# A change to a kernel

A Trainium2 kernel in Tile for eight cores. Each change is traced through the code before it is run; then its result is given, and at the end why.

## The inputs

From the reference program:

~~~python
D_MODEL = 1024
BATCH = 1
SEQ = 256
DEPTH = 2
CHUNK = 64
N_MIXERS = 2
NORM_EPS = 1e-6
ATTN_HEADS = 16
ATTN_KV_HEADS = 4
ATTN_HEAD_DIM = 64
ATTN_GROUP = ATTN_HEADS // ATTN_KV_HEADS
ATTN_WINDOW = 128
WINDOW_CHUNKS = ATTN_WINDOW // CHUNK
ROPE_THETA = 10000.0
ATTN_IN_DIM = (ATTN_HEADS + 2 * ATTN_KV_HEADS) * ATTN_HEAD_DIM
HGRN_HEADS = 8
HGRN_KEY_DIM = D_MODEL // HGRN_HEADS
HGRN_VAL_DIM = D_MODEL // HGRN_HEADS
HGRN_IN_DIM = 4 * D_MODEL
PEER_HEADS = 8
PEER_N_KEYS = 128
PEER_N_EXPERTS = PEER_N_KEYS * PEER_N_KEYS
PEER_TOPK = 16
PEER_QUERY_DIM = 256
PEER_HALF = PEER_QUERY_DIM // 2
PEER_BLOCK = 128
N_ATTN_LAYERS = (DEPTH + N_MIXERS - 1) // N_MIXERS
N_HGRN_LAYERS = DEPTH // N_MIXERS
kernel_name = "hybrid_swa_hgrn2_peer_trunk"
_drawn_inputs = setup_float32
def setup_float32(seed: int = 0) -> dict:
    key = jax.random.key(0)
    ks = jax.random.split(key, 16)
    f32 = jnp.float32
    nrm = lambda k, shape, scale: jax.random.normal(k, shape, f32) * scale
    return {
        'x': nrm(ks[0], (BATCH, SEQ, D_MODEL), 1.0),
        'mixer_norm': 1.0 + nrm(ks[1], (DEPTH, D_MODEL), 0.01),
        'attn_w_in': nrm(ks[2], (N_ATTN_LAYERS, D_MODEL, ATTN_IN_DIM), D_MODEL ** -0.5),
        'attn_sinks': nrm(ks[3], (N_ATTN_LAYERS, ATTN_HEADS), 0.5),
        'attn_w_out': nrm(ks[4], (N_ATTN_LAYERS, ATTN_HEADS * ATTN_HEAD_DIM, D_MODEL), (ATTN_HEADS * ATTN_HEAD_DIM) ** -0.5),
        'hgrn_w_in': nrm(ks[5], (N_HGRN_LAYERS, D_MODEL, HGRN_IN_DIM), D_MODEL ** -0.5),
        'hgrn_lb_raw': nrm(ks[6], (N_HGRN_LAYERS, HGRN_HEADS * HGRN_KEY_DIM), 0.5),
        'hgrn_out_norm': 1.0 + nrm(ks[7], (N_HGRN_LAYERS, HGRN_VAL_DIM), 0.01),
        'hgrn_w_out': nrm(ks[8], (N_HGRN_LAYERS, D_MODEL, D_MODEL), D_MODEL ** -0.5),
        'ffn_norm': 1.0 + nrm(ks[9], (DEPTH, D_MODEL), 0.01),
        'peer_w_q': nrm(ks[10], (DEPTH, D_MODEL, PEER_HEADS * PEER_QUERY_DIM), D_MODEL ** -0.5),
        'peer_sub_keys': nrm(ks[11], (DEPTH, PEER_HEADS, 2, PEER_N_KEYS, PEER_HALF), PEER_HALF ** -0.5),
        'peer_u': nrm(ks[12], (DEPTH, PEER_N_EXPERTS, D_MODEL), D_MODEL ** -0.5),
        'peer_v': nrm(ks[13], (DEPTH, PEER_N_EXPERTS, D_MODEL), D_MODEL ** -0.5),
        'final_norm': 1.0 + nrm(ks[14], (D_MODEL,), 0.01),
    }
def setup_float32(seed=0):
    import zlib
    import numpy as np
    out = dict(_drawn_inputs(seed))
    spreads = {}
    factors = {'mixer_norm': 6.552,
     'attn_sinks': 8.0,
     'hgrn_out_norm': 42.442,
     'ffn_norm': 25.16,
     'peer_sub_keys': 2.669,
     'peer_u': 2.932,
     'final_norm': 33.047}
    for name, (base, spread) in spreads.items():
        noise = np.random.default_rng([zlib.crc32(name.encode()), seed]).standard_normal(out[name].shape)
        drawn = base * np.exp(spread * noise) if base else spread * noise
        out[name] = __import__('jax').numpy.asarray(drawn.astype(out[name].dtype))
    for name, factor in factors.items():
        out[name] = (out[name] * factor).astype(out[name].dtype)
    return out
def setup_inputs():
    return {k: jnp.asarray(v).astype(jnp.bfloat16) for k, v in setup_float32(0).items()}
~~~

## The kernel

This version passes the check below.

~~~python
import numpy as np
import ml_dtypes
from concourse import mybir
import concourse.bass as bass
BF = mybir.dt.bfloat16
F32 = mybir.dt.float32
U16 = mybir.dt.uint16
U32 = mybir.dt.uint32
AF = mybir.ActivationFunctionType
OP = mybir.AluOpType
AX = mybir.AxisListType
RG = [list(range(8))]
NEG = -1.0e30
LNEXP = "natural_log_exp_and_others"
GELU = "gelu_and_others"
def input_shard_spec():
    e = ("core_a", "core_b", "hbm")
    return {"peer_u": (None, e, None), "peer_v": (None, e, None)}
def _tables():
    p = np.arange(128)
    bf = ml_dtypes.bfloat16
    ident = np.eye(128)
    iota = np.broadcast_to(np.arange(128)[None, :], (128, 128))
    grid = np.broadcast_to(np.repeat(np.arange(16), 16)[None, :], (128, 256))
    stack = (p[:, None] % 32 == np.arange(32)[None, :]).astype(np.float64)
    blk = (p[:, None] // 32 == np.arange(4)[None, :]).astype(np.float64)
    ones = np.ones((128, 128))
    cb = np.concatenate([ident, iota, grid, stack, blk, ones], 1).astype(bf)
    pos = np.arange(256, dtype=np.float64)
    inv = 10000.0 ** (-np.arange(0, 64, 2, dtype=np.float64) / 64)
    ang = (pos.astype(np.float32)[:, None] * inv.astype(np.float32)[None, :]).astype(np.float64)
    cos = np.concatenate([np.cos(ang), np.cos(ang)], 1).reshape(2, 128, 64).transpose(1, 0, 2).reshape(128, 128)
    sin = np.concatenate([-np.sin(ang), np.sin(ang)], 1).reshape(2, 128, 64).transpose(1, 0, 2).reshape(128, 128)
    cf = np.concatenate([ident, cos, sin], 1).astype(np.float32)
    s = p[:, None]
    t = p[None, :]
    m = []
    for l in range(7):
        m.append(((s >> (l + 1)) == (t >> (l + 1))) & (((s >> l) & 1) == 0) & (((t >> l) & 1) == 1))
    m.append(s == t)
    cm = np.stack(m, 1).reshape(128, 8 * 128).astype(np.uint16)
    d = []
    for l in range(7):
        n = 1 << l
        same = (s >> (l + 1)) == (t >> (l + 1))
        first = ((t >> l) & 1) == 0
        mid = (t >> (l + 1) << (l + 1)) + n
        d.append(same & np.where(first, (s > t) & (s < mid), (s >= mid) & (s <= t)))
    cd = np.stack(d + [s > t, d[6], s <= t], 1).reshape(128, 10 * 128).astype(bf)
    return np.ascontiguousarray(cb), np.ascontiguousarray(cf), np.ascontiguousarray(cm), np.ascontiguousarray(cd)
def kernel(tc, ins, outs):
    nc = tc.nc
    out = outs[0]
    pid = nc.partition_id()
    V, S, G, T, Y = nc.vector, nc.scalar, nc.gpsimd, nc.tensor, nc.sync
    cbn, cfn, cmn, cdn = _tables()
    cb_d = nc.inline_tensor(cbn, name="tab_bf")
    cf_d = nc.inline_tensor(cfn, name="tab_f32")
    cm_d = nc.inline_tensor(cmn, name="tab_mask")
    cd_d = nc.inline_tensor(cdn, name="tab_span")
    def exchange(dst, src, **kw):
        with tc.collective(replica_groups=RG, shared_outs=[dst], sems=1) as cc:
            (recv,) = cc.sems
            n = cc.remote_dma_broadcast_einops(dst, src, remote_sem=recv, **kw)
            cc.wait_inc(recv, n, acquire=[dst])
    def a2a(dst, src):
        exchange(dst, src, rearrange="R p S f -> S p R f")
    def gather(dst, src):
        exchange(dst, src, repeat="R p f -> S p R f")
    from contextlib import ExitStack, nullcontext
    ENG = {mybir.EngineType.PE, mybir.EngineType.Activation, mybir.EngineType.DVE}
    es = ExitStack()
    pp = es.enter_context(tc.sbuf_pool(name="pp", bufs=1))
    ps = es.enter_context(tc.psum_pool(name="ps", bufs=6))
    pt = es.enter_context(tc.psum_pool(name="pt", bufs=2))
    def bank(shape, dt=F32):
        return ps.tile(shape, dt, name="bank", tag="bank")
    cb = pp.tile([128, 676], BF, name="cb")
    cf = pp.tile([128, 384], F32, name="cf")
    cm = pp.tile([128, 8, 128], U16, name="cm")
    cd = pp.tile([128, 10, 128], BF, name="cd")
    gr = pp.tile([41, 128], BF, name="gr")
    gT = pp.tile([128, 41], F32, name="gT")
    eps = pp.tile([128, 1], F32, name="eps")
    eul = pp.tile([128, 16], F32, name="eul")
    identb = cb[:, 0:128]
    iota = cb[:, 128:256]
    grid = cb[:, 256:512].rearrange("p (i k) -> p i k", i=16)
    stack = cb[:, 512:544]
    blk = cb[:, 544:548]
    onesb = cb[:, 548:676]
    identf = cf[:, 0:128]
    cosT = cf[:, 128:256].rearrange("p (j f) -> p j f", j=2)
    sinT = cf[:, 256:384].rearrange("p (j f) -> p j f", j=2)
    ms0 = ExitStack()
    ms0.enter_context(tc.manual_schedule(engines=ENG))
    zz = pp.tile([128, 512], BF, name="zz")
    V.memset(zz[:], 0.0)
    V.memset(eps[:], 1e-6)
    V.memset(eul[:], float(np.e))
    wo = pp.tile([128, 8, 1024], BF, name="wo0", tag="wo")
    wh = pp.tile([128, 8, 4, 128], BF, name="wh")
    h = pp.tile([128, 8, 32], F32, name="h")
    kT = pp.tile([128, 2, 2, 128], BF, name="kT")
    iotaT = pp.tile([128, 128, 8], BF, name="iotaT")
    ap_ = ExitStack()
    at = ap_.enter_context(tc.sbuf_pool(name="at", bufs=1))
    xn_ = at.tile([128, 2, 1024], BF, name="xnat")
    w = at.tile([128, 8, 256], BF, name="w")
    sk = at.tile([128, 2], BF, name="sk")
    xv = ins["x"][0].rearrange("(j p) d -> p j d", p=128)
    S.dma_start(out=xn_[:, 0], in_=xv[:, 0])
    S.dma_start(out=xn_[:, 1], in_=xv[:, 1])
    S.preload_act_table_set(LNEXP)
    Y.dma_start(out=cb[:], in_=cb_d[:])
    Y.dma_start(out=gr[0:16, :], in_=ins["mixer_norm"].rearrange("l (k p) -> (l k) p", p=128))
    Y.dma_start(out=gr[16:32, :], in_=ins["ffn_norm"].rearrange("l (k p) -> (l k) p", p=128))
    Y.dma_start(out=gr[32:40, :], in_=ins["final_norm"].rearrange("(k p) -> k p", p=128))
    Y.dma_start(out=gr[40:41, :], in_=ins["hgrn_out_norm"][:, :])
    wv_ = ins["attn_w_in"][0].rearrange("(k p) c -> p k c", p=128)
    kvh = pid // 2
    for k in (slice(0, 4), slice(4, 8)):
        Y.dma_start(out=w[:, k, 0:128], in_=wv_[:, k, bass.ds(pid * 128, 128)])
        Y.dma_start(out=w[:, k, 128:192], in_=wv_[:, k, bass.ds(kvh * 64 + 1024, 64)])
        Y.dma_start(out=w[:, k, 192:256], in_=wv_[:, k, bass.ds(kvh * 64 + 1280, 64)])
    Y.dma_start(out=cf[:], in_=cf_d[:])
    Y.dma_start(out=sk[:], in_=ins["attn_sinks"][0:1, bass.ds(pid * 2, 2)].partition_broadcast(128))
    G.tensor_copy(iotaT[:], iota.unsqueeze(2).broadcast_to([128, 128, 8]))
    def gate(dst, ev):
        S.copy(dst, ev)
    def load_wq(l, ev=None):
        t = pp.tile([128, 8, 256], BF, name=f"wq{l}", tag="wq")
        if ev is not None:
            gate(t[0:1, 0, 0:1], ev)
        Y.dma_start(out=t[:], in_=ins["peer_w_q"][l].rearrange("(k p) c -> p k c", p=128)[:, :, bass.ds(pid * 256, 256)])
        return t
    def load_keys(l, ev=None):
        kn = pp.tile([128, 2, 128], BF, name="kn", tag="kn")
        if ev is not None:
            gate(kn[0:1, 0, 0:1], ev)
        Y.dma_start(out=kn[:], in_=ins["peer_sub_keys"][l, bass.ds(pid, 1)].rearrange("h c k d -> k (h c) d"))
        return kn
    def turn_keys(l, kn):
        b = pt.tile([128, 2, 128], BF, name="tb", tag="tb")
        for i in range(2):
            T.transpose(b[:, i], kn[:, i], identb)
        V.tensor_copy(kT[:, l], b[:])
    def load_wo(dst, w_, ev=None):
        wv = w_.rearrange("(k p) c -> p k c", p=128)
        for k in range(0, 8, 2):
            if ev is not None:
                gate(dst[0:1, k, 0:1], ev)
            Y.dma_start(out=dst[:, k : k + 2], in_=wv[:, k : k + 2])
    uTs, raws = {}, {}
    def load_u(l, cs, ev=None, tag="raw", bufs=4):
        uv = ins["peer_u"][l].rearrange("(e p) d -> p e d", p=128)
        for c in cs:
            raw = raws[l, c] = pp.tile([128, 2, 1024], BF, name="raw", tag=tag, bufs=bufs)
            if ev is not None:
                gate(raw[0:1, 0, 0:1], ev)
            Y.dma_start(out=raw[:], in_=uv[:, 2 * c : 2 * c + 2])
    def turn_u(l, es, eng=None):
        if l not in uTs:
            uTs[l] = pp.tile([128, 16, 8, 128], BF, name=f"uT{l}", tag="uT")
        for e in es:
            b = pt.tile([128, 8, 128], BF, name="tb", tag="tb")
            for i in range(8):
                T.transpose(b[:, i], raws[l, e // 2][:, e % 2, i * 128 : (i + 1) * 128], identb)
            if (eng or ("S", "V")[e % 2]) == "S":
                S.copy(uTs[l][:, e], b[:])
            else:
                V.tensor_copy(uTs[l][:, e], b[:])
    vts = {0: {}, 1: {}}
    def load_v(l, cs, ev=None):
        vv = ins["peer_v"][l].rearrange("(e p) d -> p e d", p=128)
        for c in cs:
            t = pp.tile([128, 2, 1024], BF, name=f"vt{l}{c}", tag="vt", bufs=11)
            if ev is not None:
                gate(t[0:1, 0, 0:1], ev)
            Y.dma_start(out=t[:], in_=vv[:, 2 * c : 2 * c + 2])
            vts[l][c] = t
    load_u(0, range(2))
    kn0 = load_keys(0)
    wq0 = load_wq(0)
    load_u(0, range(2, 4))
    load_wo(wo, ins["attn_w_out"][0])
    warm = bank([128, 512])
    def spin(n):
        for _ in range(n):
            T.matmul(warm[:], zz[:, 0:128], zz[:], start=True, stop=True)
    spin(6)
    gb = pt.tile([128, 41], BF, name="tb", tag="tb")
    T.transpose(gb[:], gr[:], identb[0:41, 0:41])
    V.tensor_copy(gT[:], gb[:])
    g_mix = [gT[:, 0:8], gT[:, 8:16]]
    g_ffn = [gT[:, 16:24], gT[:, 24:32]]
    g_fin = gT[:, 32:40]
    g_hg = gT[:, 40:41]
    sq = at.tile([128, 1024], F32, name="sq")
    ssq = at.tile([128, 2], F32, name="ssq")
    rs = at.tile([128, 2], F32, name="rs")
    xh = at.tile([128, 8, 256], BF, name="xh")
    xl0 = at.tile([128, 8, 256], BF, name="xl0")
    xT = at.tile([128, 8, 256], BF, name="xT")
    xg = at.tile([128, 2, 256], F32, name="xg")
    xo = pp.tile([128, 8, 32], BF, name="xo")
    for a in range(2):
        b = pt.tile([128, 4, 256], BF, name="tb", tag="tb")
        for k in range(4):
            for j in range(2):
                T.transpose(b[:, k, j * 128 : (j + 1) * 128], xn_[:, j, (4 * a + k) * 128 : (4 * a + k + 1) * 128], identb)
        if a == 0:
            S.copy(xT[:, 0:4], b[:])
        else:
            V.tensor_copy(xT[:, 4:8], b[:])
    for k in range(4):
        S.activation(xh[:, k], xT[:, k], AF.Copy, scale=g_mix[0][:, k : k + 1])
    for k in range(2):
        G.tensor_scalar(xg[:, k], xT[:, k], g_mix[0][:, k : k + 1], None, OP.mult)
        G.tensor_tensor(xl0[:, k], xg[:, k], xh[:, k], OP.subtract)
    for k in range(4, 8):
        V.tensor_scalar(xh[:, k], xT[:, k], g_mix[0][:, k : k + 1], None, OP.mult)
    for k in (4, 5, 6, 7, 2, 3):
        V.scalar_tensor_tensor(xl0[:, k], xT[:, k], g_mix[0][:, k : k + 1], xh[:, k], OP.mult, OP.subtract)
    V.tensor_copy(xo[:], xT[:, :, bass.ds(pid * 32, 32)])
    for j in range(2):
        S.activation(sq[:], xn_[:, j], AF.Square, accum_out=ssq[:, j : j + 1])
    S.activation(rs[:], ssq[:], AF.Ln, scale=1.0 / 1024, bias=eps[:])
    S.activation(rs[:], rs[:], AF.Exp, scale=-0.5)
    spin(6)
    qkv = [bank([128, 256]) for _ in range(2)]
    for i, xx in enumerate((xh, xl0)):
        for j in range(2):
            for n, k in enumerate((0, 1, 2, 3, 4, 5, 6, 7) if i == 0 else (4, 5, 6, 7, 2, 3, 0, 1)):
                T.matmul(qkv[j][:], xx[:, k, j * 128 : (j + 1) * 128], w[:, k], start=(n == 0 and i == 0), stop=(n == 7 and i == 1))
    cosr = at.tile([128, 2, 64], F32, name="cosr")
    sinr = at.tile([128, 2, 64], F32, name="sinr")
    nsk = at.tile([128, 2], F32, name="nsk")
    for j in range(2):
        V.tensor_scalar(cosr[:, j], cosT[:, j], rs[:, j : j + 1], None, OP.mult)
        V.tensor_scalar(sinr[:, j], sinT[:, j], rs[:, j : j + 1], None, OP.mult)
    V.tensor_scalar(nsk[:], sk[:], -1.0, None, OP.mult)
    A = at.tile([128, 2, 3, 64], F32, name="A")
    B = at.tile([128, 2, 3, 64], F32, name="B")
    C = at.tile([128, 2, 4, 64], F32, name="C")
    vw = at.tile([128, 2, 2, 2, 64], BF, name="vw")
    G.memset(vw[64:128, :, 1, 0, :], 0.0)
    TQ = [bank([128, 2, 128]) for _ in range(2)]
    qh = at.tile([128, 2, 256], BF, name="qh")
    ql = at.tile([128, 2, 256], BF, name="ql")
    for j in range(2):
        qk3 = qkv[j][:, 0:192].rearrange("p (h f) -> p h f", h=3)
        V.tensor_tensor(A[:, j], qk3, cosr[:, j].unsqueeze(1).broadcast_to([128, 3, 64]), OP.mult)
        for o, i in ((0, 32), (32, 0)):
            V.tensor_tensor(B[:, j, :, o : o + 32], qk3[:, :, i : i + 32], sinr[:, j, o : o + 32].unsqueeze(1).broadcast_to([128, 3, 32]), OP.mult)
        S.activation(vw[:, 0, 0, j], qkv[j][:, 192:256], AF.Copy, scale=rs[:, j : j + 1])
        V.tensor_tensor(C[:, j, 0:3], A[:, j], B[:, j], OP.add)
        V.tensor_tensor(C[:, j, 3], A[:, j, 2], B[:, j, 2], OP.add)
    for j in range(2):
        V.scalar_tensor_tensor(vw[:, 1, 0, j], qkv[j][:, 192:256], rs[:, j : j + 1], vw[:, 0, 0, j], OP.mult, OP.subtract)
    for i in range(2):
        G.tensor_copy(vw[0:64, i, 1], vw[0:64, i, 0])
        G.tensor_copy(vw[64:128, i, 1, 1], vw[64:128, i, 0, 0])
    sc = [[bank([128, 128]) for _ in range(2)] for _ in range(2)]
    for hh in range(2):
        V.memset(sc[0][hh][0:64, 64:128], NEG)
    for j in range(2):
        for g in range(2):
            T.transpose(TQ[j][:, g], C[:, j, 2 * g : 2 * g + 2, :].rearrange("p h f -> p (h f)"), identf)
        jc = slice(j * 128, (j + 1) * 128)
        S.copy(qh[:, :, jc], TQ[j][:])
        V.tensor_tensor(ql[:, :, jc], TQ[j][:], qh[:, :, jc], OP.subtract)
    mx = at.tile([128, 2, 2], F32, name="mx")
    nm = at.tile([128, 2, 2], F32, name="nm")
    se = at.tile([128, 2, 2], F32, name="se")
    den = at.tile([128, 2, 2], F32, name="den")
    P = at.tile([128, 2, 2, 128], F32, name="P")
    Pn = at.tile([128, 2, 2, 128], F32, name="Pn")
    ph = at.tile([128, 2, 2, 128], BF, name="ph")
    pl = at.tile([128, 2, 2, 128], BF, name="pl")
    for j in range(2):
        for hh in range(2):
            r = slice(64 * hh, 64 * hh + 64)
            for c in (2 * j, 2 * j + 1):
                par = c % 2
                o = slice(64 * par, 64 * par + 64)
                cs = slice(c * 64, c * 64 + 64)
                if par:
                    pieces = [(slice(0, 128), slice((c - 1) * 64, (c + 1) * 64))]
                else:
                    pieces = [(slice(0, 64), cs)]
                    if c:
                        pieces.append((slice(64, 128), slice((c - 1) * 64, c * 64)))
                for oc, kc in pieces:
                    for i, (a, b) in enumerate(((qh, qh), (qh, ql), (ql, qh))):
                        T.matmul(sc[j][hh][o, oc], a[r, 0, cs], b[r, 1, kc], start=(i == 0), stop=(i == 2))
        for hh in range(2):
            V.tensor_reduce(mx[:, j, hh : hh + 1], sc[j][hh][:], AX.X, OP.max)
        V.scalar_tensor_tensor(nm[:, j], mx[:, j], -0.125, nsk[:], OP.mult, OP.min)
        V.tensor_tensor(se[:, j], nm[:, j], nsk[:], OP.subtract)
        for hh in range(2):
            S.activation(P[:, j, hh], sc[j][hh][:], AF.Exp, scale=0.125, bias=nm[:, j, hh : hh + 1], accum_out=den[:, j, hh : hh + 1])
        S.activation(se[:, j], se[:, j], AF.Exp)
    turn_u(0, [0], "S")
    PT = [bank([128, 2, 128]) for _ in range(2)]
    for j in range(2):
        V.tensor_tensor(den[:, j], den[:, j], se[:, j], OP.add)
        V.reciprocal(den[:, j], den[:, j])
        for hh in range(2):
            V.tensor_scalar(Pn[:, j, hh], P[:, j, hh], den[:, j, hh : hh + 1], None, OP.mult)
            T.transpose(PT[j][:, hh], Pn[:, j, hh], identf)
    for j in range(2):
        S.copy(ph[:, j], PT[j][:])
        V.tensor_tensor(pl[:, j], PT[j][:], ph[:, j], OP.subtract)
    oT = bank([128, 256])
    for c in range(4):
        for hh in range(2):
            j, par = c // 2, c % 2
            vv = vw[:, :, 1 - par, j]
            src = slice(64 * par, 64 * par + 64)
            for i, (a, b) in enumerate(((0, ph), (1, ph), (0, pl))):
                T.matmul(oT[64 * hh : 64 * hh + 64, c * 64 : c * 64 + 64], vv[:, a], b[:, j, hh, src], start=(i == 0), stop=(i == 2))
    osb = at.tile([128, 8, 2, 32], BF, name="osb")
    oT8 = oT[:].rearrange("p (s t) -> p s t", s=8)
    S.copy(osb[:, :, 0], oT8)
    V.tensor_tensor(osb[:, :, 1], oT8, osb[:, :, 0], OP.subtract)
    orc = pp.tile([128, 8, 2, 32], BF, name="orc")
    a2a(orc[:].rearrange("p r a t -> p r (a t)"), osb[:].rearrange("p s a t -> p s (a t)"))
    load_u(0, range(4, 7), osb[0:1, 0, 1, 0:1], "vt", 11)
    turn_keys(0, kn0)
    turn_u(0, range(1, 4))
    load_u(0, range(7, 8))
    def proj_out(rc, n):
        po = bank([128, 8, n * 32])
        for d in range(8):
            for k in range(8):
                T.matmul(po[:, d], wo_cur[0][:, k, d * 128 : (d + 1) * 128], rc[:, k], start=(k == 0), stop=(k == 7))
        return po
    wo_cur = [wo]
    po = proj_out(orc[:].rearrange("p r a t -> p r (a t)"), 2)
    V.tensor_tensor(h[:], xo[:], po[:, :, 0:32], OP.add)
    V.tensor_tensor(h[:], h[:], po[:, :, 32:64], OP.add)
    ap_.close()
    ms0.close()
    pinned = []
    def pin_after(ins, table):
        with tc.issue_after(ins.ins):
            pinned.append(S.preload_act_table_set(table))
    def behind():
        return tc.issue_after(pinned.pop().ins) if pinned else nullcontext()
    def norm(pool, gain, fill=lambda: None):
        hs = pool.tile([128, 8, 32], BF, name="hs")
        hg = pool.tile([128, 8, 32], F32, name="hg")
        rb = pool.tile([128, 32], F32, name="rb")
        S.activation(hs[:], h[:], AF.Square)
        V.tensor_tensor(hg[:], h[:], gain.unsqueeze(2).broadcast_to([128, 8, 32]), OP.mult)
        ss = bank([128, 32])
        for k in range(8):
            T.matmul(ss[:], onesb, hs[:, k], start=(k == 0), stop=(k == 7))
        fill()
        S.activation(rb[:], ss[:], AF.Ln, scale=1.0 / 1024, bias=eps[:])
        pin_after(S.activation(rb[:], rb[:], AF.Exp, scale=-0.5), GELU)
        return hg[:], rb[:].unsqueeze(1).broadcast_to([128, 8, 32])
    class Half:
        def __init__(self, hf, gain, use):
            self.hf, self.gain, self.use = hf, gain, use
        def s1(self):
            hv = h[:, :, self.hf * 16 : self.hf * 16 + 16]
            self.hs = pp.tile([128, 8, 16], BF, name="hhs")
            self.hg = pp.tile([128, 8, 16], F32, name="hhg")
            with behind():
                S.activation(self.hs[:], hv, AF.Square)
            V.tensor_tensor(self.hg[:], hv, self.gain.unsqueeze(2).broadcast_to([128, 8, 16]), OP.mult)
        def s2(self):
            ss = bank([128, 16])
            for k in range(8):
                T.matmul(ss[:], onesb, self.hs[:, k], start=(k == 0), stop=(k == 7))
            rb = pp.tile([128, 16], F32, name="hrb")
            S.activation(rb[:], ss[:], AF.Ln, scale=1.0 / 1024, bias=eps[:])
            S.activation(rb[:], rb[:], AF.Exp, scale=-0.5)
            self.xb = pp.tile([128, 8, 16], BF, name="hxb", bufs=2)
            V.tensor_tensor(self.xb[:], self.hg[:], rb[:].unsqueeze(1).broadcast_to([128, 8, 16]), OP.mult)
        def s3(self):
            self.use(self.hf, self.xb)
    def peer(l, wqt, hook, halves, idle, pre, mid=lambda: None):
        with tc.manual_schedule(engines=ENG):
            peer_body(l, wqt, hook, halves, idle, pre, mid)
    def peer_body(l, wqt, hook, halves, idle, pre, mid):
        vt = vts[l]
        with tc.sbuf_pool(name=f"pe{l}", bufs=1, reuse_waits="tile") as pe:
            am = pe.tile([128, 2, 3, 128], BF, name="am")
            V.memset(am[:], 0.0)
            nrm = norm(pe, g_ffn[l], lambda: turn_u(0, [4], "V") if l == 0 else None)
            xb = pe.tile([128, 8, 32], BF, name="xb")
            V.tensor_tensor(xb[:], *nrm, OP.mult)
            xa = pe.tile([128, 8, 256], BF, name="xa")
            parts = [xa]
            if l == 0:
                xf = pe.tile([128, 8, 32], F32, name="xf")
                V.tensor_tensor(xf[:], *nrm, OP.mult)
                xlo = pe.tile([128, 8, 32], BF, name="xlo")
                V.tensor_tensor(xlo[:], xf[:], xb[:], OP.subtract)
                xl = pe.tile([128, 8, 256], BF, name="xl")
                parts.append(xl)
                with tc.collective(replica_groups=RG, shared_outs=[xa[:], xl[:]], sems=2) as cc:
                    ns = []
                    for sem, dst, src in zip(cc.sems, (xa, xl), (xb, xlo)):
                        ns.append(cc.remote_dma_broadcast_einops(dst[:], src[:].rearrange("p k t -> p (k t)"), remote_sem=sem, repeat="R p f -> S p R f"))
                    for sem, dst, n in zip(cc.sems, (xa, xl), ns):
                        cc.wait_inc(sem, n, acquire=[dst[:]])
            else:
                gather(xa[:], xb[:].rearrange("p k t -> p (k t)"))
            pre(lambda: hook("gather", parts[-1][0:1, 0, 0:1]))
            uT = uTs[l]
            xr = xa[:].rearrange("p r (k t) -> p r k t", k=8)
            q1 = pe.tile([128, 2, 2, 8, 16], BF, name="q1")
            q2 = pe.tile([128, 2, 2, 8, 16], BF, name="q2")
            qps = [bank([128, 256]) for _ in range(2)]
            for i, xx in enumerate(parts):
                xv_ = xx[:].rearrange("p r (k t) -> p r k t", k=8)
                for c in range(2):
                    for k in range(8):
                        T.matmul(qps[c][:], wqt[:, k, c * 128 : (c + 1) * 128], xv_[:, :, k], start=(i == 0 and k == 0), stop=(i == len(parts) - 1 and k == 7))
            for c in range(2):
                qv = qps[c][:].rearrange("p (r h t) -> p h r t", r=8, h=2)
                S.copy(q1[:, c], qv)
                if l == 0:
                    V.tensor_tensor(q2[:, c], qv, q1[:, c], OP.subtract)
            lists = []
            gds = []
            sv, si, ss_, Ls, lrs, cvs = {}, {}, {}, {}, {}, {}
            act = pe.tile([128, 8, 16, 32], BF, name="act")
            def scores(hf):
                sp = bank([128, 2, 128])
                qq = (q1, q2) if l == 0 else (q1,)
                for c in range(2):
                    for i, q in enumerate(qq):
                        T.matmul(sp[:, c], q[:, c, hf].rearrange("p r t -> p (r t)"), kT[:, l, c], start=(i == 0), stop=(i == len(qq) - 1))
                ss_[hf] = pe.tile([128, 2, 128], F32, name="s", bufs=2)
                S.copy(ss_[hf][:], sp[:])
            def run(ops):
                for f in ops:
                    f()
            def weave(a, b):
                r, b = [], list(b)
                for i, f in enumerate(a):
                    r.append(f)
                    if i in (1, 2, 3, 5, 6, 11, 13, 14, 15, 17):
                        r += b[:1]
                        b = b[1:]
                return r + b
            def top1(hf):
                s = ss_[hf]
                v = sv[hf] = pe.tile([128, 2, 16], F32, name="sv", bufs=2)
                ix = si[hf] = pe.tile([128, 2, 16], U16, name="si", bufs=2)
                tmp = pe.tile([128, 2, 128], F32, name="tmp", bufs=2)
                cc = lambda f: [lambda c=c: f(c) for c in range(2)]
                return (
                    cc(lambda c: V.max(v[:, c, 0:8], s[:, c]))
                    + cc(lambda c: V.match_replace(tmp[:, c], v[:, c, 0:8], s[:, c], -3.0e38))
                    + cc(lambda c: V.max(v[:, c, 8:16], tmp[:, c]))
                    + cc(lambda c: V.max_index(ix[:, c, 0:8], v[:, c, 0:8], s[:, c]))
                    + cc(lambda c: V.max_index(ix[:, c, 8:16], v[:, c, 8:16], tmp[:, c]))
                )
            def top2(hf):
                v = sv[hf]
                t = lambda shape, dt, name, bufs=2: pe.tile(shape, dt, name=name, bufs=bufs)
                sif = t([128, 2, 16], BF, "sif")
                cand = t([128, 136], F32, "cand")
                ctmp = t([128, 136], F32, "ctmp")
                cv = t([128, 16], F32, "cv")
                ci = t([128, 16], U16, "ci")
                dv = t([128, 16], F32, "dv")
                z = t([128, 1], F32, "z")
                L = t([128, 3, 16], F32, "L")
                ij = t([128, 2, 16], U16, "ij")
                ijb = t([128, 2, 16], BF, "ijb")
                jb = t([128, 2, 16], BF, "jb")
                eq = t([128, 2, 16, 16], BF, "eq", 1)
                pr = t([128, 2, 16, 16], BF, "pr", 1)
                return [
                    lambda: V.tensor_scalar(cand[:, 0:16], v[:, 1], v[:, 0, 0:1], None, OP.add),
                    lambda: V.tensor_tensor(cand[:, 16:136].rearrange("p (a b) -> p a b", b=8), v[:, 0, 1:16].unsqueeze(2).broadcast_to([128, 15, 8]), v[:, 1, 0:8].unsqueeze(1).broadcast_to([128, 15, 8]), OP.add),
                    lambda: V.max(cv[:, 0:8], cand[:]),
                    lambda: V.match_replace(ctmp[:], cv[:, 0:8], cand[:], -3.0e38),
                    lambda: V.max(cv[:, 8:16], ctmp[:]),
                    lambda: V.max_index(ci[:, 0:8], cv[:, 0:8], cand[:]),
                    lambda: V.tensor_scalar(dv[:], cv[:], cv[:, 0:1], None, OP.subtract),
                    lambda: V.max_index(ci[:, 8:16], cv[:, 8:16], ctmp[:]),
                    lambda: V.tensor_copy(sif[:], si[hf][:]),
                    lambda: V.tensor_scalar(ij[:, 0], ci[:], 3, None, OP.logical_shift_right),
                    lambda: V.tensor_scalar(ij[:, 1], ci[:], 7, None, OP.bitwise_and),
                    lambda: G.tensor_tensor(L[:, 0], eul[:], dv[:], OP.pow),
                    lambda: V.tensor_copy(jb[:], ij[:]),
                    lambda: V.tensor_scalar(ijb[:, 0], jb[:, 0], -1.0, 0.0, OP.add, OP.max),
                    lambda: V.tensor_scalar(ijb[:, 1], jb[:, 0], 1.0, 8.0, OP.is_equal, OP.mult),
                    lambda: V.tensor_tensor(ijb[:, 1], ijb[:, 1], jb[:, 1], OP.add),
                    lambda: V.tensor_tensor(eq[:], grid.unsqueeze(1).broadcast_to([128, 2, 16, 16]), ijb[:].unsqueeze(2).broadcast_to([128, 2, 16, 16]), OP.is_equal),
                    lambda: V.tensor_tensor(pr[:], eq[:], sif[:].unsqueeze(3).broadcast_to([128, 2, 16, 16]), OP.mult),
                    lambda: V.tensor_reduce(L[:, 1:3], pr[:].rearrange("p c i k -> p c k i"), AX.X, OP.add),
                    lambda: V.tensor_reduce(z[:], L[:, 0], AX.X, OP.add),
                    lambda: V.reciprocal(z[:], z[:]),
                    lambda: V.tensor_scalar(L[:, 0], L[:, 0], z[:], None, OP.mult),
                    lambda: V.tensor_copy(am[:, hf, :, bass.ds(pid * 16, 16)], L[:]),
                ]
            def send_lists(hf):
                lp = bank([128, 3, 128])
                for q in range(3):
                    T.matmul(lp[:, q], am[:, hf, q], identb, start=True, stop=True)
                lsb = pe.tile([128, 8, 3, 16], BF, name="lsb", bufs=2)
                S.copy(lsb[:].rearrange("p r q t -> p q r t"), lp[:].rearrange("p q (r t) -> p q r t", r=8))
                lrs[hf] = pe.tile([128, 8, 48], BF, name="lr", bufs=2)
                a2a(lrs[hf][:], lsb[:].rearrange("p r q t -> p r (q t)"))
            oh = {}
            def onehots(hf):
                lr = lrs[hf]
                lq = bank([128, 48])
                for r in range(8):
                    T.matmul(lq[:], identb, lr[:, r], start=(r == 0), stop=(r == 7))
                ls = pe.tile([128, 3, 16], BF, name="ls", bufs=2)
                V.tensor_copy(ls[:].rearrange("p q t -> p (q t)"), lq[:])
                oh[hf] = ls, [], []
            def onehots8(hf, p):
                ls, bts, as_ = oh[hf]
                bc_ = lambda q: ls[:, q, 8 * p : 8 * p + 8].unsqueeze(1).broadcast_to([128, 128, 8])
                bt = pe.tile([128, 128, 8], BF, name=f"bt{p}")
                a_ = pe.tile([128, 128, 8], BF, name=f"a_{p}")
                V.tensor_tensor(a_[:], iotaT[:], bc_(1), OP.is_equal)
                V.tensor_tensor(bt[:], iotaT[:], bc_(2), OP.is_equal)
                V.tensor_tensor(a_[:], a_[:], bc_(0), OP.mult)
                bts.append(bt)
                as_.append(a_)
            gs = {}
            def gates(hf, p):
                if p == 0:
                    gs[hf] = pe.tile([128, 8, 16, 16], BF, name="g")
                g = gs[hf]
                bt, a_ = oh[hf][1][p], oh[hf][2][p]
                for t4 in (0, 4):
                    b = bank([128, 4, 128])
                    for i in range(4):
                        T.matmul(b[:, i], bt[:, :, t4 + i], a_[:, :, t4 + i], start=True, stop=True)
                    ov = g[:].rearrange("p s i t -> p (s i) t")[:, :, 8 * p + t4 : 8 * p + t4 + 4]
                    iv = b[:].rearrange("p t i -> p i t")
                    if p == 0 or t4 == 0:
                        S.copy(ov, iv)
                    else:
                        V.tensor_copy(ov, iv)
            def send_gates(hf):
                gd = pe.tile([128, 8, 16, 16], BF, name="gd")
                a2a(gd[:].rearrange("p r i t -> p r (i t)"), gs[hf][:].rearrange("p s i t -> p s (i t)"))
                return gd
            def acts(*units, between=lambda: None):
                for u in units:
                    e = 2 * u
                    b = bank([128, 2, 256])
                    for i in range(2):
                        for k in range(8):
                            T.matmul(b[:, i], uT[:, e + i, k], xr[:, :, k], start=(k == 0), stop=(k == 7))
                        if i == 0:
                            between()
                    with behind():
                        last = S.activation(act[:, :, e : e + 2].rearrange("p r e t -> p e r t"), b[:].rearrange("p e (r t) -> p e r t", r=8), AF.Gelu)
                return last
            def gated(hf, gd):
                H = [pe.tile([128, 8, 8, 16], BF, name=f"H{i}", bufs=2) for i in range(2)]
                for i in range(2):
                    e = slice(8 * i, 8 * i + 8)
                    V.tensor_tensor(H[i][:], gd[:, :, e], act[:, :, e, hf * 16 : hf * 16 + 16], OP.mult)
                pv = pe.tile([128, 8, 8, 16], BF, name="pv")
                return H, pv
            def down(dh, H, pv, after={}, fine=False):
                b = None
                for d in range(4):
                    if d == 0 or fine and d == 2:
                        b = bank([128, 4, 128])
                    col = (dh * 4 + d) * 128
                    for e in range(16):
                        T.matmul(b[:, d], vt[e // 2][:, e % 2, col : col + 128], H[e // 8][:, :, e % 8, :], start=(e == 0), stop=(e == 15))
                    for f in after.get(d, ()):
                        f()
                    if d == 3 or fine and d == 1:
                        d0 = d - 1 if fine else 0
                        ov = pv[:, :, dh * 4 + d0 : dh * 4 + d + 1].rearrange("p s d t -> p d s t")
                        iv = b[:, d0 : d + 1].rearrange("p d (s t) -> p d s t", s=8)
                        if dh == 0 or fine and d == 1:
                            V.tensor_copy(ov, iv)
                        else:
                            S.copy(ov, iv)
            def send_out(pv):
                rv = pe.tile([128, 8, 128], BF, name="rv")
                a2a(rv[:], pv[:].rearrange("p s d t -> p s (d t)"))
                return rv
            def add_out(hf, rv):
                sm = bank([128, 8, 16])
                for r in range(8):
                    T.matmul(sm[:], identb, rv[:, r], start=(r == 0), stop=(r == 7))
                hv = h[:, :, hf * 16 : hf * 16 + 16]
                V.tensor_tensor(hv, hv, sm[:], OP.add)
            scores(0)
            scores(1)
            acts(0, 1)
            run(top1(0))
            run(weave(top2(0), top1(1)))
            acts(2)
            acts(3, between=lambda: send_lists(0))
            mid()
            t2 = top2(1)
            acts(4)
            run(t2[:10])
            onehots(0)
            onehots8(0, 0)
            hook("lists0", lrs[0][0:1, 0, 0:1])
            acts(5)
            gates(0, 0)
            onehots8(0, 1)
            acts(6, between=lambda: gates(0, 1))
            gd0 = send_gates(0)
            run(t2[10:])
            last = acts(7)
            pin_after(last, LNEXP)
            send_lists(1)
            H0, pv0 = gated(0, gd0)
            def late():
                onehots(1)
                onehots8(1, 0)
                onehots8(1, 1)
                hook("lists1", lrs[1][0:1, 0, 0:1])
            down(0, H0, pv0, {0: [late], 2: [lambda: gates(1, 0)], 3: [lambda: gates(1, 1)]})
            gd1 = send_gates(1)
            down(1, H0, pv0)
            rv0 = send_out(pv0)
            H1, pv1 = gated(1, gd1)
            hook("g1", gd1[0:1, 0, 0, 0:1])
            ha, hb = halves
            down(0, H1, pv1, {1: [lambda: add_out(0, rv0), ha.s1], 3: [ha.s2]})
            down(1, H1, pv1, {1: [ha.s3]}, fine=True)
            rv1 = send_out(pv1)
            idle()
            add_out(1, rv1)
            hb.s1()
            hb.s2()
            hb.s3()
    whv = ins["hgrn_w_in"][0].rearrange("(k p) (q c) -> p k q c", p=128, q=4)
    nxt = {}
    def load_wh(qs, ev):
        for q in qs:
            gate(wh[0:1, 0, q, 0:1], ev)
            Y.dma_start(out=wh[:, :, q], in_=whv[:, :, q, bass.ds(pid * 128, 128)])
    def hook0(name, ev):
        if name == "gather":
            load_v(0, range(0, 8), ev)
            load_wh((1, 0, 2, 3), ev)
        elif name == "lists0":
            load_u(1, range(0, 3), ev)
        elif name == "lists1":
            load_u(1, range(3, 4), ev)
            gate(cm[0:1, 0, 0:1], ev)
            Y.dma_start(out=cm[:], in_=cm_d[:].rearrange("p (l t) -> p l t", l=8))
            gate(cd[0:1, 0, 0:1], ev)
            Y.dma_start(out=cd[:], in_=cd_d[:].rearrange("p (l t) -> p l t", l=10))
        elif name == "g1":
            nxt["kn"] = load_keys(1, ev)
            nxt["wq"] = load_wq(1, ev)
            nxt["wo"] = pp.tile([128, 8, 1024], BF, name="wo1", tag="wo")
            load_wo(nxt["wo"], ins["hgrn_w_out"][0], ev)
            load_v(1, range(0, 1), ev)
    def hook1(name, ev):
        pass
    xah = [pp.tile([128, 8, 128], BF, name=f"xah{hf}") for hf in range(2)]
    ph_ = {}
    def spread(hf, xb):
        gather(xah[hf][:], xb[:].rearrange("p k t -> p (k t)"))
    def mix_in(hf):
        xr = xah[hf][:].rearrange("p r (k t) -> p r k t", k=8)
        for n, q in (("f", 1), ("q", 0), ("i", 2), ("g", 3)):
            if hf == 0:
                ph_[n] = bank([128, 256])
            dst = ph_[n][:].rearrange("p (r h t) -> p h r t", r=8, h=2)[:, hf]
            for k in range(8):
                T.matmul(dst, wh[:, k, q], xr[:, :, k], start=(k == 0), stop=(k == 7))
    halves0 = [Half(hf, g_mix[1], spread) for hf in range(2)]
    half_a = lambda: mix_in(0)
    def pre0(loads):
        turn_u(0, range(5, 12))
        loads()
        turn_u(0, range(12, 14))
    def pre1(loads):
        turn_u(1, range(12, 16))
    peer(0, wq0, hook0, halves0, half_a, pre0, mid=lambda: turn_u(0, range(14, 16), "S"))
    wo1 = nxt["wo"]
    wq1 = nxt["wq"]
    ms = ExitStack()
    ms.enter_context(tc.manual_schedule(engines=ENG))
    orc2 = pp.tile([128, 8, 32], BF, name="orc2")
    with tc.sbuf_pool(name="hg", bufs=1, reuse_waits="tile") as hp:
        Sm = hp.tile([128, 2, 128], BF, name="Sm")
        V.memset(Sm[:], 0.0)
        turn_keys(1, nxt["kn"])
        turn_u(1, range(0, 8))
        mix_in(1)
        pf, pq, pi, pg = [ph_[n] for n in "fqig"]
        ev = xah[1][0:1, 0, 0:1]
        load_u(1, range(4, 8), ev)
        load_v(1, range(1, 5), ev)
        f32t = lambda name: hp.tile([128, 256], F32, name=name)
        bft = lambda name: hp.tile([128, 256], BF, name=name)
        def absv(dst, src):
            S.activation(dst[:], src[:], AF.Abs)
        def softplus(dst, src):
            S.activation(dst[:], src[:], AF.Exp, scale=-1.0)
            S.activation(dst[:], dst[:], AF.Ln, bias=1.0)
        def logsig(dst, x, sp_):
            V.scalar_tensor_tensor(dst[:], x[:], 0.0, sp_[:], OP.min, OP.subtract)
        af, lf = f32t("af"), f32t("lf")
        absv(af, pf)
        softplus(af, af)
        logsig(lf, pf, af)
        lh = hp.tile([128, 2, 256], BF, name="lh")
        V.tensor_copy(lh[:, 0], lf[:])
        V.tensor_tensor(lh[:, 1], lf[:], lh[:, 0], OP.subtract)
        lt = pt.tile([128, 2, 2, 128], BF, name="tb", tag="tb")
        for i in range(2):
            for j in range(2):
                T.transpose(lt[:, i, j], lh[:, i, j * 128 : (j + 1) * 128], identb)
        lT = hp.tile([128, 2, 2, 128], BF, name="lT")
        V.tensor_copy(lT[:], lt[:])
        aq, lq = f32t("aq"), f32t("lq")
        absv(aq, pq)
        softplus(aq, aq)
        logsig(lq, pq, aq)
        kk = f32t("kk")
        V.tensor_tensor(kk[:], lf[:], pf[:], OP.subtract)
        kb, qb = bft("kb"), bft("qb")
        S.activation(lq[:], lq[:], AF.Exp)
        S.activation(kb[:], kk[:], AF.Exp)
        V.tensor_tensor(qb[:], pq[:], lq[:], OP.mult)
        vT = bft("vT")
        E = hp.tile([128, 8, 256], BF, name="E")
        zq = hp.tile([128, 8, 256], BF, name="zq")
        zk = hp.tile([128, 8, 256], BF, name="zk")
        S7 = hp.tile([128, 128], BF, name="S7")
        def span(a):
            b = bank([128, 2, 2, 128])
            for j in range(2):
                m = cd[:, 8:10] if a == 3 and j == 1 else cd[:, 2 * a : 2 * a + 2]
                for i in range(2):
                    T.matmul(b[:, :, j], lT[:, i, j], m, start=(i == 0), stop=(i == 1))
            S.activation(E[:, 2 * a : 2 * a + 2].rearrange("p l t -> p (l t)"), b[:].rearrange("p l j t -> p (l j t)"), AF.Exp)
        def scaled(a):
            for z, w_ in ((zk, kb), (zq, qb)):
                V.tensor_tensor(z[:, 2 * a : 2 * a + 2], E[:, 2 * a : 2 * a + 2], w_[:].unsqueeze(1).broadcast_to([128, 2, 256]), OP.mult)
        def pairs(a):
            b = bank([128, 2, 2, 128])
            for i in range(2):
                l = 2 * a + i
                lhs = zk[:, l] if l < 7 else kb[:]
                rhs = zq[:, l] if l < 7 else qb[:]
                for j in range(2):
                    js = slice(j * 128, (j + 1) * 128)
                    T.matmul(b[:, i, j], lhs[:, js], rhs[:, js], start=True, stop=True)
            return b
        def take(a, b):
            for i in range(2):
                V.copy_predicated(Sm[:], cm[:, 2 * a + i].unsqueeze(1).broadcast_to([128, 2, 128]), b[:, i])
        span(3)
        span(2)
        S.copy(vT[:], pi[:])
        scaled(3)
        span(1)
        b3 = pairs(3)
        b7 = bank([128, 128])
        T.matmul(b7[:], zk[:, 7, 0:128], zq[:, 7, 128:256], start=True, stop=True)
        scaled(2)
        take(3, b3)
        span(0)
        b2 = pairs(2)
        S.copy(S7[:], b7[:])
        vp = pt.tile([128, 2, 128], BF, name="tb", tag="tb")
        for j in range(2):
            T.transpose(vp[:, j], vT[:, j * 128 : (j + 1) * 128], identb)
        scaled(1)
        take(2, b2)
        b1 = pairs(1)
        vb = hp.tile([128, 2, 128], BF, name="vb")
        S.copy(vb[:], vp[:])
        ag, lg = f32t("ag"), f32t("lg")
        absv(ag, pg)
        softplus(ag, ag)
        scaled(0)
        take(1, b1)
        b0 = pairs(0)
        logsig(lg, pg, ag)
        S.activation(lg[:], lg[:], AF.Exp)
        take(0, b0)
        o = bank([128, 256])
        T.matmul(o[:, 128:256], vb[:, 0], S7[:], start=True, stop=False)
        T.matmul(o[:, 128:256], vb[:, 1], Sm[:, 1], start=False, stop=True)
        T.matmul(o[:, 0:128], vb[:, 0], Sm[:, 0], start=True, stop=True)
        os_ = bft("os_")
        S.activation(os_[:], o[:], AF.Square)
        sgg = f32t("sgg")
        V.scalar_tensor_tensor(sgg[:], pg[:], g_hg, lg[:], OP.mult, OP.mult)
        og = f32t("og")
        V.tensor_tensor(og[:], o[:], sgg[:], OP.mult)
        ss = bank([128, 256])
        T.matmul(ss[:], onesb, os_[:], start=True, stop=True)
        rb = f32t("rb2")
        S.activation(rb[:], ss[:], AF.Ln, scale=1.0 / 128, bias=eps[:])
        S.activation(rb[:], rb[:], AF.Exp, scale=-0.5)
        ob = hp.tile([128, 8, 32], BF, name="ob")
        V.tensor_tensor(ob[:].rearrange("p s t -> p (s t)"), og[:], rb[:], OP.mult)
        a2a(orc2[:], ob[:])
        turn_u(1, range(8, 12))
        load_v(1, range(5, 8), ob[0:1, 0, 0:1])
    wo_cur[0] = wo1
    po = proj_out(orc2[:], 1)
    V.tensor_tensor(h[:], h[:], po[:], OP.add)
    ms.close()
    def finish(hf, yb):
        yt = pt.tile([16, 8, 128], BF, name="tb", tag="tb")
        for k in range(8):
            T.transpose(yt[:, k], yb[:, k], identb)
        ys = pp.tile([16, 1024], BF, name="ys", tag=f"xah{hf}")
        yv = yt[:].rearrange("p k d -> p (k d)")
        S.copy(ys[:, 0:512], yv[:, 0:512])
        V.tensor_copy(ys[:, 512:1024], yv[:, 512:1024])
        ya = pp.tile([16, 8, 1024], BF, name="ya", tag=("wo", "uT")[hf])
        gather(ya[:], ys[:])
        Y.dma_start(out=out[0].rearrange("(r h t) d -> h t r d", r=8, h=2)[hf], in_=ya[:])
    halves1 = [Half(hf, g_fin, finish) for hf in range(2)]
    peer(1, wq1, hook1, halves1, lambda: None, pre1)
    es.close()
~~~

## The check

Each version is built for the chip and then run in the instruction-level simulator with its race detector on. The run must end, and the outputs must be finite and agree with the reference within bounds. A version can fail by a data race, a semaphore race, a deadlock, NaN or inf, wrong values, a read of memory that it has not written, or a refusal by the build. The simulator fills memory that was never written with NaN and refuses most reads of bytes that still belong to an earlier tile. Tile gives a tile its slot at its first write; tiles of one tag take their slots in the order in which the code first writes them, while other ready work may be reordered; a deadlock over slots is found when the kernel is built.

## Change 1, to the kernel above

~~~diff
--- before.py
+++ after.py
@@ -184,8 +184,8 @@
     wq0 = load_wq(0)
     load_u(0, range(2, 4))
     load_wo(wo, ins["attn_w_out"][0])
-    warm = bank([128, 512])
     def spin(n):
+        warm = bank([128, 512])
         for _ in range(n):
             T.matmul(warm[:], zz[:, 0:128], zz[:], start=True, stop=True)
     spin(6)
@@ -390,7 +390,7 @@
         with tc.sbuf_pool(name=f"pe{l}", bufs=1, reuse_waits="tile") as pe:
             am = pe.tile([128, 2, 3, 128], BF, name="am")
             V.memset(am[:], 0.0)
-            nrm = norm(pe, g_ffn[l], lambda: turn_u(0, [4], "V") if l == 0 else None)
+            nrm = norm(pe, g_ffn[l], lambda: turn_u(l, [4 if l == 0 else 10], "V"))
             xb = pe.tile([128, 8, 32], BF, name="xb")
             V.tensor_tensor(xb[:], *nrm, OP.mult)
             xa = pe.tile([128, 8, 256], BF, name="xa")
@@ -606,11 +606,16 @@
             acts(3, between=lambda: send_lists(0))
             mid()
             t2 = top2(1)
-            acts(4)
             run(t2[:10])
-            onehots(0)
-            onehots8(0, 0)
-            hook("lists0", lrs[0][0:1, 0, 0:1])
+            def first():
+                onehots(0)
+                onehots8(0, 0)
+                hook("lists0", lrs[0][0:1, 0, 0:1])
+            if l == 0:
+                first()
+                acts(4)
+            else:
+                acts(4, between=first)
             acts(5)
             gates(0, 0)
             onehots8(0, 1)
@@ -633,13 +638,17 @@
             H1, pv1 = gated(1, gd1)
             hook("g1", gd1[0:1, 0, 0, 0:1])
             ha, hb = halves
-            down(0, H1, pv1, {1: [lambda: add_out(0, rv0), ha.s1], 3: [ha.s2]})
-            down(1, H1, pv1, {1: [ha.s3]}, fine=True)
+            down(0, H1, pv1, {3: [lambda: add_out(0, rv0), ha.s1]})
+            down(1, H1, pv1, {0: [ha.s2], 1: [ha.s3]}, fine=True)
             rv1 = send_out(pv1)
             idle()
             add_out(1, rv1)
             hb.s1()
+            if l == 1:
+                spin(4)
             hb.s2()
+            if l == 1:
+                spin(4)
             hb.s3()
     whv = ins["hgrn_w_in"][0].rearrange("(k p) (q c) -> p k q c", p=128, q=4)
     nxt = {}
@@ -650,11 +659,12 @@
     def hook0(name, ev):
         if name == "gather":
             load_v(0, range(0, 8), ev)
-            load_wh((1, 0, 2, 3), ev)
+            load_wh((1, 0), ev)
         elif name == "lists0":
-            load_u(1, range(0, 3), ev)
+            load_wh((2, 3), ev)
+            load_u(1, range(0, 2), ev)
         elif name == "lists1":
-            load_u(1, range(3, 4), ev)
+            load_u(1, range(2, 3), ev)
             gate(cm[0:1, 0, 0:1], ev)
             Y.dma_start(out=cm[:], in_=cm_d[:].rearrange("p (l t) -> p l t", l=8))
             gate(cd[0:1, 0, 0:1], ev)
@@ -664,7 +674,7 @@
             nxt["wq"] = load_wq(1, ev)
             nxt["wo"] = pp.tile([128, 8, 1024], BF, name="wo1", tag="wo")
             load_wo(nxt["wo"], ins["hgrn_w_out"][0], ev)
-            load_v(1, range(0, 1), ev)
+            load_u(1, range(3, 4), ev)
     def hook1(name, ev):
         pass
     xah = [pp.tile([128, 8, 128], BF, name=f"xah{hf}") for hf in range(2)]
@@ -686,7 +696,7 @@
         loads()
         turn_u(0, range(12, 14))
     def pre1(loads):
-        turn_u(1, range(12, 16))
+        turn_u(1, range(11, 16))
     peer(0, wq0, hook0, halves0, half_a, pre0, mid=lambda: turn_u(0, range(14, 16), "S"))
     wo1 = nxt["wo"]
     wq1 = nxt["wq"]
@@ -697,12 +707,12 @@
         Sm = hp.tile([128, 2, 128], BF, name="Sm")
         V.memset(Sm[:], 0.0)
         turn_keys(1, nxt["kn"])
-        turn_u(1, range(0, 8))
+        turn_u(1, range(0, 6))
         mix_in(1)
         pf, pq, pi, pg = [ph_[n] for n in "fqig"]
         ev = xah[1][0:1, 0, 0:1]
-        load_u(1, range(4, 8), ev)
-        load_v(1, range(1, 5), ev)
+        load_u(1, range(4, 7), ev)
+        load_v(1, range(0, 5), ev)
         f32t = lambda name: hp.tile([128, 256], F32, name=name)
         bft = lambda name: hp.tile([128, 256], BF, name=name)
         def absv(dst, src):
@@ -811,7 +821,8 @@
         ob = hp.tile([128, 8, 32], BF, name="ob")
         V.tensor_tensor(ob[:].rearrange("p s t -> p (s t)"), og[:], rb[:], OP.mult)
         a2a(orc2[:], ob[:])
-        turn_u(1, range(8, 12))
+        turn_u(1, range(6, 10))
+        load_u(1, range(7, 8))
         load_v(1, range(5, 8), ob[0:1, 0, 0:1])
     wo_cur[0] = wo1
     po = proj_out(orc2[:], 1)
@@ -829,5 +840,5 @@
         gather(ya[:], ys[:])
         Y.dma_start(out=out[0].rearrange("(r h t) d -> h t r d", r=8, h=2)[hf], in_=ya[:])
     halves1 = [Half(hf, g_fin, finish) for hf in range(2)]
-    peer(1, wq1, hook1, halves1, lambda: None, pre1)
+    peer(1, wq1, hook1, halves1, lambda: spin(10), pre1)
     es.close()
~~~

### Trace

1. Hunks in order.
 - `spin` makes its own `warm = bank([128, 512])` per call (PSUM tag `bank`, 6 slots).
 - `norm`'s fill becomes `turn_u(l, [4 if l == 0 else 10], "V")` (tag `tb`, `uT`, `raw`).
 - `acts(4)` moves after `run(t2[:10])`. At l=0 it follows `first()`; at l=1 it has `first` in its middle (bank order, S order).
 - `down(0, H1…)`: `add_out(0)` and `ha.s1` go to d=3, and `ha.s2` goes to d=0 of the next `down`.
 - `spin(4)` twice at l=1, and `spin(10)` as peer 1's idle.
 - `hook0`: `load_wh((2, 3))` moves to lists0; layer-1 `raw` chunks become 0-1, 2, 3 over lists0, lists1, g1; `load_v(1, 0)` leaves g1.
 - hg section: turns 0-5 and 6-9, loads of u 4-6 and 7, v 0-4. `pre1` turns 11-15.

2. `spin` and the bank order at the start. In first-write order: warm, warm, qkv0, qkv1, then sc00 and sc01 (`V.memset(sc[0][hh][0:64, 64:128], NEG)` precedes the transposes), then TQ0, TQ1, sc10, sc11. The first six fill all six slots. TQ0 and TQ1 need the two warms, whose only accessors are PE matmuls earlier in PE order. sc10 and sc11 need two more slots. The last reads of qkv are the `vw[:, 1, 0, j]` subtractions on V, written before any sc10 matmul. No slot waits on later code. A warm is `[128,512]` fp32 = 2048 bytes, one bank, with `start=True, stop=True`; nobody reads it.

3. Does the closure survive? `spin` reads `zz`, in `pp`, which closes only at `es.close()`. `bank` is in scope. The peer-1 calls lie inside `peer_body`, so PE runs in program order there.

4. Bank pressure from the late spins. At `idle()` in peer 1 the `down` banks have copies already in the code (`V.tensor_copy(ov, iv)` or `S.copy`). After that come warm, sm, warm, ss, warm: five tiles, each predecessor's readers earlier in program order. Peer 0's idle is still `mix_in(0)`, and the `if l == 1` keeps spins away from the four live `ph_` banks.

5. Raw ring, tag `raw`, 4 slots. Write order for layer 0: u0,0; u0,1; u0,2; u0,3; u0,7 (into u0,0's slot after e=0,1). Chunks 4-6 use tag `vt`.
 - lists0: u1,0 takes u0,1's slot (e=2,3 turned before the peer) and u1,1 takes u0,2's (e=4 in norm, e=5 in `pre0`).
 - lists1: u1,2 takes u0,3's (e=6,7 in `pre0`).
 - g1: u1,3 takes u0,7's (e=14,15 in `mid`).
 - hg: `turn_u(1, range(0, 6))` reads chunks 0,1,2, exactly the three freed for `load_u(1, range(4, 7))`.
 - `turn_u(1, range(6, 10))` reads chunks 3 and 4, then `load_u(1, range(7, 8))` takes u1,3's slot.

6. Could the ungated u1,7 load block the Y queue for ever? It waits for the transposes of e=6,7, which need u1,3, issued at g1 of peer 0. Transposes e=8,9 need u1,4, gated on `xah[1]` and also earlier. The v 5-7 loads behind it are needed only by peer 1's `down`. There is no ring.

7. Does every expert block get turned before `acts` reads it? Layer 1: 0-5, 6-9, 10 in norm, 11-15 in `pre1`. Layer 0: 0, 1-3, 4, 5-11, 12-13, 14-15. Each has sixteen, with e=14,15 of layer 0 in `mid` before `acts(7)`. At norm of peer 1, `uTs[1]` exists and `raws[1, 5]` was written by the hg load. At e=11 `raws[1, 5]` is still held, since its last read is the transposes of e=11 themselves.

8. The `vt` ring, 11 slots: u0,4-6, then v0,0-7, fill all 11. Then v1,0 to v1,2 follow u0,4-6, turned in `pre0`; v1,3 onward follow v0 chunks last read in peer 0's second `down`, before hg. The three gated by `ob` come later still. All eight `vts[1][c]` exist before peer 1 indexes them.

9. `wh` columns. `mix_in(0)` reads q 1,0,2,3 at idle. Gate and DMA for q=2,3 now come at lists0, still earlier in code, so the read has a recorded writer. The gate element and DMA touch the same tile, and Tile orders that overlap.

10. The `first` move. At l=0, S runs the lists0 gates before `acts(4)`'s Gelu. The gates wait for `lrs[0]`, whose source `lsb` was copied by S inside `acts(3)`, earlier. PE waits in `onehots(0)` on the same exchange; nothing feeding that exchange comes from `acts(4)`. At l=1 `between()` runs after the i=0 group has stopped; `lq` is another bank, so the later i=1 `start` cannot clear an open group. The Gelu reads `b` after both. The V order (`t2[:10]`, `ls`, one-hots) is unchanged, and so `bt0` and `a_0` are still written before `gates(0, 0)`.

11. The `down` move. After d=3 of `down(0, H1)`: `sm` matmuls, V add into `h`, Square on S, `hg` on V, then V copies `b`. `sm` is a second bank beside `b`, and `rv0` comes from an exchange already issued. `ha.s2` at d=0 of the fine `down` reads `self.hs` and `self.hg`, made by `s1` just before; `ha.s3` at d=1 reads `xb` from `s2`. Could `hb.s1` overwrite `hhs` early? It is written after `ha.s2` in program order, and tag reuse waits. `rv` has one buffer: rv1's exchange still follows `add_out(0)`, so the local read is recorded first. Exchange order, ha's gather then `send_out(pv1)`, is the same.

12. Activation tables: the list `pinned` holds LNEXP after `acts(7)`, and the next `behind()` is still in `ha.s1`. In between only `S.copy` runs on S besides the gates, and the Trainium skill says copy is in every table set. No Ln or Exp precedes `ha.s1`.

13. Weighing: the riskiest new access is u1,7's load into u1,3's slot without a gate, closed by the transposes of e=6,7 standing before it in the code and by Tile's release of the tile. Next is TQ's reuse of warm banks, closed by PE order. Values are unchanged, since only ordering moved, and no new pool bytes appear. No fault found; the forecast is a pass.

Verdict before the run: it passes the check (chance of passing: 90 in 100).

### Result

The version passed the check.

## Why change 1 passed

A near version deadlocked:

~~~text
concourse.bass_interp.DeadlockException: Deadlock detected!
Tile raw_1695 (needed by I-1696, InstTensorCopy from kernel.py::130) is waiting for a slot of tag 'raw' (without tag= or offset=, a tile's tag is its name) of pool 'pp' (bufs=4); all of that tag's slots are held by raw_1337, raw_1686, raw_1689, raw_1692.
If the tiles on a line above must be live at the same time, raise bufs= for their tag or give some of them another tag.
Core 0, ins I-1697, InstDMACopy from kernel.py::161 deadlocked waiting for instruction I-1696, InstTensorCopy from kernel.py::130 to complete in instruction I-1697
[cut]
~~~

From that version to this one:

~~~diff
--- before.py
+++ after.py
@@ -712,5 +712,5 @@
         pf, pq, pi, pg = [ph_[n] for n in "fqig"]
         ev = xah[1][0:1, 0, 0:1]
-        load_u(1, range(4, 8), ev)
+        load_u(1, range(4, 7), ev)
         load_v(1, range(0, 5), ev)
         f32t = lambda name: hp.tile([128, 256], F32, name=name)
@@ -823,4 +823,5 @@
         a2a(orc2[:], ob[:])
         turn_u(1, range(6, 10))
+        load_u(1, range(7, 8))
         load_v(1, range(5, 8), ob[0:1, 0, 0:1])
     wo_cur[0] = wo1
~~~

The place that could most easily have broken is tag `raw` of `pp`, four slots, in the second layer. When `load_u(1, range(4, 7))` is reached, the slots belong to chunks 0 to 3. `turn_u(1, range(0, 6))` stands earlier and reads chunks 0, 1 and 2, so exactly three slots come free. Chunk 3, loaded at `g1`, is read only by e=6 and 7 in `turn_u(1, range(6, 10))`. The passing version therefore writes chunk 7 after that line, with `load_u(1, range(7, 8))`.

The near version asked for all four in `load_u(1, range(4, 8), ev)`. Its message fits: `raw_1686`, `raw_1689` and `raw_1692` are likely chunks 4 to 6, `raw_1337` likely chunk 3, and `raw_1695` chunk 7. Its first write, I-1696, is the gate `S.copy(dst, ev)`, and the DMA I-1697 waits behind it. The hg section is under `manual_schedule`, so the gate sat on the Activation engine ahead of the copies and exponentials that lead to the transposes of e=6 and 7, the only release of chunk 3.

In the kernel before the change `turn_u(1, range(0, 8))` read chunks 0 to 3 first, which made four loads safe. The rule comes from the stated Tile slot behaviour and the message: a slot's next tile must have its first write after the old tile's last read in program order where, as here, that read waits behind that write.

The trace in hindsight. The forecast was right. Steps 5 and 6 decided it: three slots freed by `turn_u(1, range(0, 6))`, and chunk 7 loaded after the transposes of e=6 and 7. Two steps hold false words. Step 8: v0 chunks "last read in peer 0's second `down`"; `down` is called four times per peer and each call reads all eight chunks, so the last read is in the fourth, `down(1, H1, pv1, {0: [ha.s2], 1: [ha.s3]}, fine=True)`, still before hg. Step 13: "only ordering moved"; the change also adds `spin(4)` twice and `spin(10)` in the second layer, whose results nothing reads. The pass settles the slot orders of `raw`, `vt` and `bank` in the build and simulator; a chip run was not run.

To carry over. When a change shortens the work that frees a ring's tiles before a batch of loads, count the tiles whose last read stands before each load's first write, gate included, and compare with the slots that batch needs.
